# A change to a kernel

A Trainium2 kernel in raw Bass. Each change is traced through the code before it is run; then its result is given, and at the end why.

## The inputs

From the reference program:

~~~python
D_MODEL = 2048
BATCH = 1
SEQ = 256
DEPTH = 1
PLE_DIM = 256
D_FF = 5632
EPS = 1e-6
MLA_HEADS = 8
QK_NOPE = 128
QK_ROPE = 64
QK_HEAD = QK_NOPE + QK_ROPE
V_HEAD = 128
Q_LORA = 512
KV_LORA = 256
ROPE_BASE = 10000.0
Q_BLOCK = 128
MLA_OUT = MLA_HEADS * V_HEAD
MLA_IN = Q_LORA + KV_LORA + QK_ROPE
RWKV_HEAD = 64
RWKV_HEADS = 16
RWKV_DIM = RWKV_HEADS * RWKV_HEAD
DECAY_LORA = 64
AAA_LORA = 64
GATE_LORA = 128
GN_EPS = 64e-5
RWKV_IN = 3 * RWKV_DIM + DECAY_LORA + AAA_LORA + GATE_LORA
D_MIX = MLA_OUT + RWKV_DIM
D_IN = MLA_IN + RWKV_IN
kernel_name = "hymba_mla_rwkv7_macaron_ple"
~~~

The reference program's inputs, by name, type and shape:

~~~text
x: float32 [1, 256, 2048]
p: float32 [1, 1, 256, 256]
norm_ffn1: float32 [1, 2048]
w1_gate: float32 [1, 2048, 5632]
w1_up: float32 [1, 2048, 5632]
w1_down: float32 [1, 5632, 2048]
norm_mix: float32 [1, 2048]
w_in: float32 [1, 2048, 4160]
q_a_norm: float32 [1, 512]
w_q_b: float32 [1, 512, 1536]
kv_a_norm: float32 [1, 256]
w_kv_b: float32 [1, 256, 2048]
q_norm: float32 [1, 192]
k_norm: float32 [1, 192]
mu_shift: float32 [1, 3328]
w0: float32 [1, 1024]
w_w2: float32 [1, 64, 1024]
a0: float32 [1, 1024]
w_a2: float32 [1, 64, 1024]
w_g2: float32 [1, 128, 1024]
k_k: float32 [1, 1024]
k_a: float32 [1, 1024]
r_k: float32 [1, 16, 64]
ln_x_w: float32 [1, 1024]
ln_x_b: float32 [1, 1024]
w_out: float32 [1, 2048, 2048]
norm_ffn2: float32 [1, 2048]
w2_gate: float32 [1, 2048, 5632]
w2_up: float32 [1, 2048, 5632]
w2_down: float32 [1, 5632, 2048]
norm_ple: float32 [1, 2048]
w_ple_gate: float32 [1, 2048, 2048]
w_ple_proj: float32 [1, 256, 2048]
~~~

## The kernel

This version passes the check below. Parts that the changes do not touch are left out, as marked.

~~~python
from contextlib import ExitStack
import numpy as np
import concourse.bass as bass
from concourse import mybir
F32 = mybir.dt.float32
F32R = mybir.dt.float32r
U32 = mybir.dt.uint32
ALU = mybir.AluOpType
ACT = mybir.ActivationFunctionType
X_AXIS = mybir.AxisListType.X
P = 128
SEQ, D, FF, PLE = 256, 2048, 5632, 256
TT = SEQ // P
# ... lines 14 to 17 left out
Q_LORA, KV_LORA = 512, 256
MLA_IN = Q_LORA + KV_LORA + ROPE
RH, RN = 16, 64
# ... lines 21 to 24 left out
EPS, GN_EPS = 1e-6, 64e-5
CHUNK = 64
NCHUNK = SEQ // CHUNK
# ... lines 28 to 41 left out
PROJ = FFN2 + FFN_BLOCKS
GATE = PROJ + 2
BLOCKS = GATE + 16
def block_width(n):
    if WIN <= n < QB:
# ... lines 47 to 53 stand in the diff
    rate = -np.exp(-0.5)
    parts = {
        "ident": s == t,
        "cum_in": rate * (same & (s <= t)),
        "cum_ex": rate * (same & (s < t)),
        "cum_all": rate * ((s // CHUNK) == np.arange(2)[None, :]),
        "mask_b": np.concatenate([-1.0 * (same & (s < t)), same & (s <= t)], 1),
        "mask_k": np.concatenate([same & (s < t), same & (s <= t)], 1),
        "mask_bt": -1.0 * (same & (s > t)),
        "two_heads": (s // RN) == (t // RN),
# ... lines 64 to 80 left out
def hybrid_layer(nc, table, w, out, DEBUG=None):
    where = constant_table()[1]
    ctx = ExitStack()
    with ctx:
# ... lines 85 to 104 left out
        HT = base[0]
# ... lines 106 to 114 left out
        def const(name):
            a, n = where[name]
            return con[:, a:a + n]
# ... lines 118 to 160 left out
        alpha = sb("alpha", [P, TT, 256])
        B_ = sb("B_", [P, TT, 256])
        Kd = sb("Kd", [P, TT, 256])
        R_ = sb("R_", [P, TT, 256])
        vv = sb("vv", [P, TT, 256])
        gg = sb("gg", [P, TT, 256])
        bonus = sb("bonus", [P, TT, 256])
        lnc = sb("lnc", [P, 2, 256])
# ... lines 169 to 171 left out
        X = sb("X", [P, 8, P], at=HT)
        Q = sb("Q", [P, 8, P], at=HT + 4096)
        XT = sb("XT", [P, 8, P])
        AB = sb("AB", [P, 8, 256])
        AK = sb("AK", [P, 8, 256])
        FT = sb("FT", [P, 8, P])
        PCM = sb("PCM", [P, NCHUNK, 2, P])
# ... lines 179 to 181 left out
        U = sb("U", [P, TT, 256])
        S = sb("S", [P, 2, P])
        oo = sb("oo", [P, TT, 256])
        tmp = sb("tmp", [P, TT, 256])
        hsg = sb("hsg", [P, 2, 8])
        wl3 = sb("wl3", [P, 3, 256])
        hsf = sb("hsf", [P, 2, 8])
        pc = sb("pc", [P, 2, NCHUNK])
        base[0] = WHI0
        zz = sb("zz", [P, TT, 3, 256])
        pv3 = sb("pv3", [P, TT, 3, 256])
        gc = sb("gc", [P, 6, 256])
        aa = sb("aa", [P, TT, 256])
        sigw = sb("sigw", [P, TT, 256])
        ggn = sb("ggn", [P, TT, 256])
# ... lines 197 to 203 left out
        bon = sb("bon", [P, TT, 256])
        assert base[0] <= WHI0 + 4 * BLK * (WHI + WLO)
        z_dram = nc.dram_tensor("z_scratch", [SEQ + 1, RWKV_IN], F32, kind="Internal").ap()
        PS = ctx.enter_context(nc.psum_tensor("PS", [P, 8, COLS], F32))
        ident = const("ident")
        def sem(name):
            return ctx.enter_context(nc.semaphore(name))
        ident_loaded, gains_loaded, x_loaded, con_loaded = map(sem, ("ident_loaded", "gains_loaded", "x_loaded", "con_loaded"))
        raw_loaded = [sem(f"raw_loaded{k}") for k in range(RAW)]
        hi_ready, lo_ready, block_used = map(sem, ("hi_ready", "lo_ready", "block_used"))
        gains_turned, banks_read = sem("gains_turned"), sem("banks_read")
        xT_turned, xT_hi_ready, xT_ready = map(sem, ("xT_turned", "xT_hi_ready", "xT_ready"))
        squares, var_ready, rstd_ready = sem("squares"), sem("var_ready"), sem("rstd_ready")
# ... lines 217 to 223 stand in the diff
        lora_mixed, lora_curved, lora_turned, lora_ready = map(sem, ("lora_mixed", "lora_curved", "lora_turned", "lora_ready"))
        lat_squares, lat_turned, lat_hi, lat_ready = map(sem, ("lat_squares", "lat_turned", "lat_hi", "lat_ready"))
        q_evac, kv_evac, q_squares, q_summed, k_squares = map(sem, ("q_evac", "kv_evac", "q_squares", "q_summed", "k_squares"))
        qkn_ready, v4_ready, qk_turned, qT_ready, kT_ready = map(sem, ("qkn_ready", "v4_ready", "qk_turned", "qT_ready", "kT_ready"))
        scored, neg_max, exps, probs_ready, probs_turned = map(sem, ("scored", "neg_max", "exps", "probs_ready", "probs_turned"))
        PT_a, PT_v, attended, head_hi, heads_out = map(sem, ("PT_a", "PT_v", "attended", "head_hi", "heads_out"))
# ... lines 230 to 236 stand in the diff
        y_done, y_ready, w1_done, w1_ready, w2_done, w2_ready = map(
            sem, ("y_done", "y_ready", "w1_done", "w1_ready", "w2_done", "w2_ready"))
        ws_done, u_ready, rs_copied, ds_done, s_ready, ou_done, ou_read = map(
            sem, ("ws_done", "u_ready", "rs_copied", "ds_done", "s_ready", "ou_done", "ou_read"))
        o_ready, o_turned = sem("o_ready"), sem("o_turned")
        proj_evac, p_loaded, p_turned, p_hi, p_ready, gate_ready, y_added, stored = map(
            sem, ("proj_evac", "p_loaded", "p_turned", "p_hi", "p_ready", "gate_ready", "y_added", "stored"))
# ... lines 244 to 247 left out
        def load_block(sp, n, src, it=0):
            kt, c = src.shape[1], src.shape[2]
            if n >= RAW:
                sp.wait_ge(lo_ready, n - RAW + 1 + 12 * it)
            sp.dma_start(raw[:, n % RAW, 0:kt * c].rearrange("p (k c) -> p k c", k=kt), src).then_inc(
                raw_loaded[n % RAW], 16)
        def split_hi(act, n, it=0):
# ... lines 255 to 261 left out
        def split_lo(dve, n, it=0):
# ... lines 263 to 270 left out
        def products(pe, n, hi, lo, kts, banks, cols, first, last, it=0):
            pe.wait_ge(lo_ready, n + 1 + 12 * it)
            wd = cols * len(banks)
            for j, kt in enumerate(kts):
                for t in range(TT):
                    for g in range(len(banks)):
                        acc = PS[:, banks[g][t], 0:cols]
# ... lines 278 to 315 left out
        def h_turn(pe, f, i, it=0):
# ... lines 317 to 323 left out
        def down(pe, f, n, i, it=0):
# ... lines 325 to 346 left out
        def silu(act, f, B, it=0):
# ... lines 348 to 351 left out
        def hT_part_hi(act, f, i, it=0):
# ... lines 353 to 370 left out
        def hidden(dve, f, n, i, it=0):
# ... lines 372 to 377 left out
        def hT_part_lo(dve, f, i, it=0):
# ... lines 379 to 382 left out
        def update_x(dve, n, j, factor, it=0):
# ... lines 384 to 445 left out
        def z_out(act, ci):
# ... lines 447 to 450 left out
            for t in range(TT):
                dst = zl[:, t, :] if ci == 0 else zm[:, t, 0:cols] if ci == 1 else zm[:, t, Q_LORA:MLA_IN] if ci == 2 \
# ... lines 453 to 455 left out
        def act_w_in(act):
            act.wait_ge(rstd_ready, 2)
            for s in range(4 * NCH):
# ... lines 459 to 472 left out
                if s == 25:
                    act.wait_ge(lat_turned, 1)
                    for kt in range(6):
                        dst = hT_hi[:, kt, :] if kt < 4 else kvT_hi[:, kt - 4, :]
# ... lines 477 to 512 left out
        def link(dve, ins, per=0, it=0):
# ... lines 514 to 583 left out
        def pe_mla(pe):
            with pe.Fori(0, HEADS // 4) as it:
# ... lines 586 to 601 left out
                for hh in range(4):
                    acc = PS[:, 2 + hh // 2, (hh % 2) * SEQ:(hh % 2 + 1) * SEQ]
# ... lines 604 to 606 left out
                for k in range(3):
                    pe.wait_ge(probs_ready, 2 * it + (1 if k == 0 else 2))
                    for hh in range(4):
                        src = sc0[:, hh, :] if k == 0 else sc1[:, hh, (k - 1) * P:k * P]
# ... lines 611 to 642 left out
        def dve_mla(dve):
            first, per = links[0], MLA_LINKS
            q4 = q[:, :, :].rearrange("p t (h d) -> p t h d", h=HEADS)
            kv4 = kv[:, :, :].rearrange("p t (h d) -> p t h d", h=HEADS)
            with dve.Fori(0, HEADS // 4) as it:
                def chain(ins):
                    link(dve, ins, per, it)
# ... lines 650 to 659 left out
                for i, (sc, n) in enumerate(((sc0, P), (sc1, SEQ))):
                    dve.wait_ge(scored, 2 * it + i + 1)
                    src = PS[:, 0, :].rearrange("p (h k) -> p h k", h=4) if i == 0 else \
# ... lines 663 to 680 left out
        GROUPS = RH // 4
        def pool_aux(pool):
            pool.wait_ge(con_loaded, 16)
            nc.gpsimd.memset(zeros[:, :], 0.0).then_inc(zero_row, 1)
            pool.wait_ge(zero_row, 1)
# ... lines 686 to 695 left out
            pool.dma_start(mul[:, :], w["mu_shift"][3 * RD:].unsqueeze(0).broadcast_to([P, LORA])).then_inc(lora_loaded, 16)
            pool.dma_start(gqk[:, 0, :], w["q_norm"].unsqueeze(0).broadcast_to([P, QK])).then_inc(gqk_loaded, 16)
            pool.dma_start(gqk[:, 1, :], w["k_norm"].unsqueeze(0).broadcast_to([P, QK])).then_inc(gqk_loaded, 16)
# ... lines 699 to 702 left out
                pool.wait_ge(z_evac, ci + 1)
                c = (ci - 3) * COLS
                pool.dma_start(z_dram[1:SEQ + 1, c:c + COLS].rearrange("(t p) c -> p t c", p=P), zst[:, ci % 2, :, :]).then_inc(
                    z_stored[ci % 2], 16)
# ... lines 707 to 723 stand in the diff
                c = bass.ds(256 * r + k * RD, 256)
                sp.dma_start(zz[:, :, k, :], z_dram[1:SEQ + 1, c].rearrange("(t p) c -> p t c", p=P)).then_inc(group_loaded, 16)
                sp.dma_start(pv3[:, :, k, :], z_dram[0:SEQ, c].rearrange("(t p) c -> p t c", p=P)).then_inc(group_loaded, 16)
                sp.dma_start(gc[:, k, :], w["mu_shift"][c].unsqueeze(0).broadcast_to([P, 256])).then_inc(group_loaded, 16)
            for k, name in enumerate(("k_k", "k_a", "r_k")):
                v = w[name] if name != "r_k" else w[name].rearrange("h n -> (h n)")
                sp.dma_start(gc[:, 3 + k, :], v[cols].unsqueeze(0).broadcast_to([P, 256])).then_inc(group_loaded, 16)
            for k, (m, b) in enumerate((("w_w2", "w0"), ("w_a2", "a0"))):
                sp.dma_start(wl3[0:64, k, :], w[m][:, cols]).then_inc(group_loaded, 16)
                sp.dma_start(wl3[64:65, k, :], w[b][cols].unsqueeze(0)).then_inc(group_loaded, 16)
            sp.dma_start(wl3[:, 2, :], w["w_g2"][:, cols]).then_inc(group_loaded, 16)
        def norm_loads(sp, r):
            for k, name in enumerate(("ln_x_w", "ln_x_b")):
                sp.dma_start(lnc[:, k, :], w[name][bass.ds(256 * r, 256)].unsqueeze(0).broadcast_to([P, 256])).then_inc(norm_loaded, 16)
        def sp_rwkv(sp):
            sp.wait_ge(z_stored[0], 48)
            sp.wait_ge(z_stored[1], 48)
            sp.wait_ge(heads_out, 2)
# ... lines 742 to 754 stand in the diff
            return a.rearrange("p s (b two l) -> p s b two l", two=2, l=l)[:, :, :, 0, :]
        HALF_BANKS = ((6, 4, 5), (7, 2, 3))
        def pe_gates(pe, r, part):
            if part == 0:
                pe.wait_ge(heads_out, 1 + r) if not isinstance(r, int) or r else pe.wait_ge(heads_out, 2)
                pe.wait_ge(group_loaded, LOADS * r + LOADS)
                for k in range(2):
                    for t in range(TT):
                        ins = nc.tensor.matmul(PS[:, k, t * 256:(t + 1) * 256], lora_t[0:65, k, t * P:(t + 1) * P],
                                               wl3[0:65, k, :], start=True, stop=True)
            elif part == 1:
                pe.wait_ge(gates_ready, 2 * r + 2)
                for t in range(TT):
                    nc.tensor.matmul(PS[:, 0, t * 256:(t + 1) * 256], lora_t[:, 2, t * P:(t + 1) * P], wl3[:, 2, :],
                                     start=True, stop=True)
                    ins = nc.tensor.matmul(PS[:, 1, t * 256:(t + 1) * 256], const("cum_in"), sigw[:, t, :], start=True, stop=True)
            else:
                pe.wait_ge(exps_ready, 5 * r + 3)
                for t in range(TT):
                    nc.tensor.matmul(PS[:, 0, t * 256:(t + 1) * 256], const("cum_ex"), sigw[:, t, :], start=True, stop=True)
                    for pr in range(2):
                        ins = nc.tensor.matmul(PS[:, 1, pr * 4 + 2 * t:pr * 4 + 2 * t + 2], sigw[:, t, pr * P:(pr + 1) * P],
                                               const("cum_all"), start=True, stop=True)
            ins.then_inc(lora_out, 1)
        def systems(lo=0, hi=8):
            return [(s, s // 4, (s // 2) % 2, s % 2) for s in range(lo, hi)]
        def pe_scores(pe, r):
            for k, src in enumerate((alpha, B_, Kd, R_)):
# ... lines 783 to 785 left out
                for pr in range(2):
                    for t in range(TT):
                        ins = nc.tensor.transpose(PS[:, k, (2 * pr + t) * P:(2 * pr + t + 1) * P],
                                                  src[:, t, pr * P:(pr + 1) * P], ident)
                ins.then_inc(turned, 1)
            pe.wait_ge(AR_a, 3 * r + 3)
            pe.wait_ge(AR_v, 3 * r + 3)
            if not isinstance(r, int):
                pe.wait_ge(ou_read, r)
            for s, t, pr, par in systems():
                ins = nc.tensor.matmul(PS[:, 4 + s // 2, (s % 2) * 256:(s % 2 + 1) * 256], BTm[:, par, pr, t * P:(t + 1) * P],
                                       ART[:, pr, t, :, :], start=True, stop=True)
                if s % 2:
                    ins.then_inc(ab_done, 1)
            for s, t, pr, par in systems():
                ins = nc.tensor.matmul(PS[:, s // 2, (s % 2) * 256:(s % 2 + 1) * 256], KTm[:, par, pr, t * P:(t + 1) * P],
                                       ART[:, pr, t, :, :], start=True, stop=True)
                if s % 2:
                    ins.then_inc(ak_done, 1)
            for s, t, pr, par in systems():
                if s % 4 == 0:
                    pe.wait_ge(ab_ready, 4 * r + s // 4 + 1)
                ins = nc.tensor.matmul(PS[:, 4 + s // 4, (s % 4) * P:(s % 4 + 1) * P], ART[:, pr, t, 0, :],
# ... lines 809 to 845 stand in the diff
            for s, t, pr, par in systems():
                ins = nc.tensor.matmul(PS[:, 6 + t, (s % 4) * P:(s % 4 + 1) * P], X[:, s, :], Y[:, 2 * (s // 2):2 * (s // 2) + 2, :],
                                       start=True, stop=True)
            ins.then_inc(w2_done, 1)
            pe.wait_ge(w1_ready, r + 1)
            for c in range(NCHUNK):
                t, rows = c // 2, slice((c % 2) * CHUNK, (c % 2 + 1) * CHUNK)
                pe.wait_ge(s_ready, 4 * r + c + 1)
                for pr in range(2):
                    ins = nc.tensor.matmul(PS[:, 4, pr * P:(pr + 1) * P], W1T[:, pr, t, :], S[:, pr, :], start=True, stop=True)
                ins.then_inc(ws_done, 1)
                if c:
                    pe.wait_ge(rs_copied, 4 * r + c)
# ... lines 859 to 882 stand in the diff
            ins.then_inc(o_turned, 1)
        def pe_rwkv(pe):
# ... lines 885 to 897 stand in the diff
        def act_gates(act, r, part):
            act.wait_ge(lora_out, 3 * r + part + 1)
            if part == 0:
                for k, dst in enumerate((sigw, aa)):
                    nc.scalar.activation(dst[:, :, :], tiles(PS[:, k, :]), ACT.Sigmoid).then_inc(gates_ready, 1)
            elif part == 1:
                nc.scalar.activation(ggn[:, :, :], tiles(PS[:, 0, :]), ACT.Copy).then_inc(exps_ready, 1)
                nc.scalar.activation(pinv[:, :, :], tiles(PS[:, 1, :]), ACT.Exp, scale=-1.0).then_inc(exps_ready, 1)
                nc.scalar.activation(pin[:, :, :], tiles(PS[:, 1, :]), ACT.Exp).then_inc(exps_ready, 1)
            else:
# ... lines 908 to 913 stand in the diff
            for par in range(2):
                rows = slice(par * RN, (par + 1) * RN)
# ... lines 916 to 935 stand in the diff
            act.wait_ge(y_done, r + 1)
# ... lines 937 to 943 stand in the diff
                wt = W2[:, t, :].rearrange("p (a b c) -> p a b c", a=2, b=2)
                for par in range(2):
                    ins = nc.scalar.activation(wt[:, :, par, :], own_half(PS[:, 6 + t, :], par), ACT.Copy)
                ins.then_inc(w2_ready, 1)
            for c in range(NCHUNK):
                rows = slice((c % 2) * CHUNK, (c % 2 + 1) * CHUNK)
                act.wait_ge(ws_done, 8 * r + 2 * c + 2)
                nc.scalar.activation(oo[rows, c // 2, :], PS[rows, 5, 0:256], ACT.Copy).then_inc(rs_copied, 1)
        def act_out(act, r):
            act.wait_ge(o_turned, r + 1)
            nc.scalar.activation(xT_hi[:, bass.ds(2 * r + HEADS, 2), :], PS[:, 0, :].rearrange("p (a s) -> p a s", a=2),
                                 ACT.Copy).then_inc(head_hi, 1)
        def act_rwkv(act):
# ... lines 957 to 977 stand in the diff
            def chain(ins):
                link(dve, ins, *loop)
            def tt(o, a, b, op):
# ... lines 981 to 1040 stand in the diff
                                    const("mask_bt").unsqueeze(1).broadcast_to([P, 4, P]), ALU.mult).then_inc(ft_ready, 1)
                dve.wait_ge(xinit, 2 * r + 2)
                dve.wait_ge(ft_ready, 2 * r + 2)
                dve.wait_ge(ab_ready, 4 * r + 4)
# ... lines 1045 to 1054 stand in the diff
                            if not (k and last):
# ... lines 1056 to 1069 stand in the diff
                    else:
                        chain(ins)
                dve.wait_ge(w2_ready, 2 * r + 2)
                for c in range(NCHUNK):
                    rows = slice((c % 2) * CHUNK, (c % 2 + 1) * CHUNK)
                    dve.wait_ge(ws_done, 8 * r + 2 * c + 1)
# ... lines 1076 to 1111 stand in the diff
                                f32(xT_hi[:, bass.ds(2 * r + HEADS, 2), :]), ALU.subtract).then_inc(heads_out, 1)
            v.memset(BTm[:, :, :, :], 0.0)
            v.memset(KTm[:, :, :, :], 0.0)
            chain(v.memset(Q[:, :, :], 0.0))
# ... lines 1116 to 1139 stand in the diff
        @block.sync
        def _(sp):
            sp.dma_start(ident, table[:, 0:P]).then_inc(ident_loaded, 16)
            for k, (name, n) in enumerate((("norm_ffn1", 16), ("norm_mix", 16), ("norm_ffn2", 16), ("norm_ple", 16),
                                           ("q_a_norm", 4), ("kv_a_norm", 2))):
# ... lines 1145 to 1148 left out
            def ffn_loads(B, g, u, d):
# ... lines 1150 to 1152 left out
                def downs(n, rows, it=0):
                    for j in range(4):
                        load_block(sp, n + j, w[d].rearrange("(k p) n -> p k n", p=P)[:, rows, j * COLS:(j + 1) * COLS], it)
                up_or_gate(g, B, slice(0, COLS))
                up_or_gate(u, B + 4, slice(0, COLS))
# ... lines 1158 to 1188 left out
        def _(pool):
# ... lines 1190 to 1197 left out
        def _(pe):
# ... lines 1199 to 1238 left out
        def _(act):
# ... lines 1240 to 1289 left out
        def _(dve):
# ... lines 1291 to 1353 left out
~~~

## The check

Each version is built for the chip and then run in the instruction-level simulator with its race detector on. The run must end, and the outputs must be finite and agree with the reference within bounds. A version can fail by a data race, a semaphore race, a deadlock, NaN or inf, wrong values, a read of memory that it has not written, or a refusal by the build. The simulator fills memory that was never written with NaN and refuses most reads of bytes that still belong to an earlier tile. The race detector takes semaphore waits and drains, with what follows from them, as order. Queue order serves between TensorE's matmuls and transposes, except in the row-tile case below; on another engine it does not order a compute instruction's write after an earlier compute instruction's read, whatever the distance. It also counts as data races, when nothing orders them, two engines on one PSUM bank and 32-partition quadrant, reads included; two matmuls from different row tiles of one tiling mode into one bank and quadrant; and two Pool instructions in which different Q7 cores both read or both write the same 16 partitions, the cores being counted from each operand's start partition. A wait on an engine's compute instruction covers its earlier compute instructions. Most reads of SBUF or PSUM bytes last written under another tensor's name are refused, padding included.

## Change 1, to the kernel above

~~~diff
--- before.py
+++ after.py
@@ -47,7 +47,7 @@
         return 4 * WIN_CHUNKS[(n - WIN) // 4][1]
     return BLK
 LEVELS = (1, 2, 4, 8, 16, 32)
-MLA_LINKS, RWKV_LINKS = 7, 28
+MLA_LINKS, RWKV_LINKS, POOL_LINKS = 7, 17, 6
 def constant_table():
     s, t = np.arange(P)[:, None], np.arange(P)[None, :]
     same = (s // CHUNK) == (t // CHUNK)
@@ -217,7 +217,7 @@
         qk_var, qk_rstd = sem("qk_var"), sem("qk_rstd")
         silu_ready, h_ready, h_turned, hT_hi_ready, hT_ready = map(
             sem, ("silu_ready", "h_ready", "h_turned", "hT_hi_ready", "hT_ready"))
-        vec, act_chain, zero_row = sem("vec"), sem("act_chain"), sem("zero_row")
+        vec, pool_chain, zero_row = sem("vec"), sem("pool_chain"), sem("zero_row")
         z_evac, lora_stored, zero_stored = sem("z_evac"), sem("lora_stored"), sem("zero_stored")
         z_stored = [sem(f"z_stored{k}") for k in range(2)]
         lora_loaded, gqk_loaded = sem("lora_loaded"), sem("gqk_loaded")
@@ -230,7 +230,9 @@
         group_loaded, norm_loaded, lora_out, gates_ready, exps_ready = map(
             sem, ("group_loaded", "norm_loaded", "lora_out", "gates_ready", "exps_ready"))
         kk_var, kk_pow, out_var, out_pow = map(sem, ("kk_var", "kk_pow", "out_var", "out_pow"))
-        front_ready, handed, turned, AR_a, AR_v = map(sem, ("front_ready", "handed", "turned", "AR_a", "AR_v"))
+        front_ready, v_handed, handed, turned, AR_a, AR_v = map(
+            sem, ("front_ready", "v_handed", "handed", "turned", "AR_a", "AR_v"))
+        shift_ready, PCM_ready, out_centred = sem("shift_ready"), sem("PCM_ready"), sem("out_centred")
         ab_done, ak_done, ft_done, ab_ready, ak_ready, ft_ready = map(
             sem, ("ab_done", "ak_done", "ft_done", "ab_ready", "ak_ready", "ft_ready"))
         xinit, inv_q, inv_qs, inv_x, inv_ready = map(sem, ("xinit", "inv_q", "inv_qs", "inv_x", "inv_ready"))
@@ -707,17 +709,58 @@
             for k in range(2):
                 pool.wait_ge(qk_var, k + 1)
                 power(ssq[:, k, :, :].rearrange("p t h -> p (t h)"), "minus_half", qk_rstd)
-            def kk_norm(r):
+            pool_rwkv(pool)
+        bonus_ready = sem("bonus_ready")
+        def bc_t(a):
+            return a.unsqueeze(1).broadcast_to([P, TT, 256])
+        def by_head(a):
+            return a.rearrange("p t (h n) -> p (t h) n", n=RN)
+        def per_head(a):
+            return a.unsqueeze(2).broadcast_to([P, 8, RN])
+        def pool_rwkv(pool):
+            g = nc.gpsimd
+            steps = [0, 0, 0]
+            def tt(o, a, b, op):
+                steps[0] += 1
+                g.tensor_tensor(o, a, b, op).then_inc(pool_chain, 1)
+                pool.wait_ge(pool_chain, steps[0] + steps[1] * steps[2] if steps[1] else steps[0])
+            def shift(r):
+                pool.wait_ge(group_loaded, LOADS * r + LOADS)
+                tt(pv3[:, :, :, :], pv3[:, :, :, :], zz[:, :, :, :], ALU.subtract)
+                tt(pv3[:, :, :, :], pv3[:, :, :, :], gc[:, 0:3, :].unsqueeze(1).broadcast_to([P, TT, 3, 256]), ALU.mult)
+                g.tensor_tensor(zz[:, :, :, :], zz[:, :, :, :], pv3[:, :, :, :], ALU.add).then_inc(shift_ready, 1)
                 pool.wait_ge(kk_var, r + 1)
                 power(hsf[:, 0, :], "half", kk_pow)
-            def out_factor(r):
+            def chunk_decay(r):
+                pool.wait_ge(exps_ready, 5 * r + 5)
+                g.tensor_tensor(PCM[:, :, :, :], const("two_heads").unsqueeze(1).unsqueeze(1).broadcast_to([P, NCHUNK, 2, P]),
+                                pc[:, :, :].rearrange("p a c -> p c a").unsqueeze(3).broadcast_to([P, NCHUNK, 2, P]),
+                                ALU.mult).then_inc(PCM_ready, 1)
+            def finish(r):
+                o_ = oo[:, :, :]
                 pool.wait_ge(out_var, r + 1)
                 power(hsg[:, 1, :], "minus_half", out_pow)
-            kk_norm(0)
+                pool.wait_ge(out_pow, r + 1)
+                pool.wait_ge(norm_loaded, 32 * r + 32)
+                tt(by_head(o_), by_head(o_), per_head(hsg[:, 1, :]), ALU.mult)
+                tt(o_, o_, bc_t(lnc[:, 0, :]), ALU.mult)
+                tt(o_, o_, bc_t(lnc[:, 1, :]), ALU.add)
+                tt(o_, o_, bonus[:, :, :], ALU.add)
+                g.tensor_tensor(o_, o_, gg[:, :, :], ALU.mult).then_inc(o_ready, 1)
+            shift(0)
+            chunk_decay(0)
+            first = steps[0]
             with pool.Fori(0, GROUPS - 1) as it:
-                kk_norm(it + 1)
-                out_factor(it)
-            out_factor(GROUPS - 1)
+                steps[1:] = [POOL_LINKS, it]
+                shift(it + 1)
+                pool.wait_ge(s_ready, 4 * it + 4)
+                chunk_decay(it + 1)
+                pool.wait_ge(handed, 2 * it + 2)
+                finish(it)
+            assert steps[0] - first == POOL_LINKS, steps[0] - first
+            steps[:] = [first + POOL_LINKS * (GROUPS - 1), 0, 0]
+            pool.wait_ge(handed, 2 * GROUPS)
+            finish(GROUPS - 1)
         def rwkv_loads(sp, r):
             cols = bass.ds(256 * r, 256)
             for k in range(3):
@@ -742,13 +785,14 @@
             rwkv_loads(sp, 0)
             norm_loads(sp, 0)
             with sp.Fori(0, GROUPS - 1) as it:
-                sp.wait_ge(handed, 3 * it + 3)
+                sp.wait_ge(v_handed, it + 1)
                 sp.wait_ge(front_ready, 4 * it + 4)
                 rwkv_loads(sp, it + 1)
                 sp.wait_ge(heads_out, 3 + it)
                 norm_loads(sp, it + 1)
         LOADS = 16 * (9 + 3 + 4 + 1)
         INV = LEVELS[1:]
+        EARLY, LATER = (0, 1), (2, 3, 4)
         def odd_cols(a, l):
             return a.rearrange("p s (b two l) -> p s b two l", two=2, l=l)[:, :, :, 1, :]
         def even_cols(a, l):
@@ -809,37 +853,44 @@
                                        BTm[:, par, pr, t * P:(t + 1) * P], start=True, stop=True)
                 if s % 4 == 3:
                     ins.then_inc(ft_done, 1)
-        def pe_inverse(pe, r, nxt):
-            for n, l in enumerate(INV):
+        def pe_inverse(pe, r, levels, nxt):
+            for n in levels:
                 for h in range(2):
                     pe.wait_ge(inv_ready, 20 * r + (2 if n == 0 else 4 * n + 2 * h))
                     for s, *_ in systems(4 * h, 4 * h + 4):
                         ins = nc.tensor.matmul(PS[:, HALF_BANKS[h][0], (s % 4) * P:(s % 4 + 1) * P], FT[:, s, :], X[:, s, :],
                                                start=True, stop=True)
                     ins.then_inc(inv_q, 1)
-                if nxt is not None and 1 <= n <= 3:
-                    pe_gates(pe, nxt, n - 1)
+                if nxt is not None and n in LATER:
+                    pe_gates(pe, nxt, n - LATER[0])
                 for h in range(2):
+                    if (n, h) == (0, 1):
+                        pe.wait_ge(ak_ready, 4 * r + 4)
                     pe.wait_ge(inv_qs, 10 * r + 2 * n + h + 1)
                     for s, *_ in systems(4 * h, 4 * h + 4):
                         ins = nc.tensor.matmul(PS[:, HALF_BANKS[h][1], (s % 4) * P:(s % 4 + 1) * P], XT[:, s, :], Q[:, s, :],
                                                start=True, stop=True)
                     ins.then_inc(inv_x, 1)
-                    if l != INV[-1]:
+                    if n < len(INV) - 1:
                         for s, *_ in systems(4 * h, 4 * h + 4):
                             ins = nc.tensor.matmul(PS[:, HALF_BANKS[h][2], (s % 4) * P:(s % 4 + 1) * P], Q[:, s, :], XT[:, s, :],
                                                    start=True, stop=True)
                         ins.then_inc(inv_x, 1)
-        def pe_state(pe, r):
+        def own_tokens(pe, t):
+            for s, _, pr, par in systems(4 * t, 4 * t + 4):
+                ins = nc.tensor.matmul(PS[:, 6 + t, (s % 4) * P:(s % 4 + 1) * P], AB[:, s, P:256], U[:, t, pr * P:(pr + 1) * P],
+                                       start=False, stop=s % 4 == 3)
+            ins.then_inc(ou_done, 1)
+        def pe_state(pe, r, nxt):
             pe.wait_ge(ak_ready, 4 * r + 4)
-            pe.wait_ge(handed, 3 * r + 3)
+            pe.wait_ge(v_handed, r + 1)
             for s, t, pr, par in systems():
-                ins = nc.tensor.matmul(PS[:, 3 * t, (s % 4) * P:(s % 4 + 1) * P], AK[:, s, 0:P], vv[:, t, pr * P:(pr + 1) * P],
+                ins = nc.tensor.matmul(PS[:, 6 + t, (s % 4) * P:(s % 4 + 1) * P], AK[:, s, 0:P], vv[:, t, pr * P:(pr + 1) * P],
                                        start=True, stop=True)
             ins.then_inc(y_done, 1)
             pe.wait_ge(inv_ready, 20 * r + 20)
             for s, t, pr, par in systems():
-                ins = nc.tensor.matmul(PS[:, 1 + t, (s % 4) * P:(s % 4 + 1) * P], alpha[:, t, pr * P:(pr + 1) * P], X[:, s, :],
+                ins = nc.tensor.matmul(PS[:, 4 + t, (s % 4) * P:(s % 4 + 1) * P], alpha[:, t, pr * P:(pr + 1) * P], X[:, s, :],
                                        start=True, stop=True)
             ins.then_inc(w1_done, 1)
             pe.wait_ge(y_ready, 2 * r + 2)
@@ -859,24 +910,29 @@
                 for pr in range(2):
                     ins = nc.tensor.matmul(PS[:, 5, pr * P:(pr + 1) * P], ART[:, pr, t, 1, :], S[:, pr, :], start=True, stop=True)
                 ins.then_inc(ws_done, 1)
-                pe.wait_ge(u_ready, 4 * r + c + 1)
+                if c == 0 and nxt is not None:
+                    pe.wait_ge(exps_ready, 5 * nxt + 5)
                 if c < NCHUNK - 1:
-                    if c == 0:
-                        pe.wait_ge(w2_ready, 2 * r + 2)
                     for pr in range(2):
                         cc = slice(pr * P, (pr + 1) * P)
-                        nc.tensor.matmul(PS[:, 6, cc], B_[rows, t, cc], U[rows, t, cc], start=True, stop=False)
-                        ins = nc.tensor.matmul(PS[:, 6, cc], Kd[rows, t, cc], vv[rows, t, cc], start=False, stop=True)
+                        nc.tensor.matmul(PS[:, pr, 0:P], ident, S[:, pr, :], start=True, stop=False)
+                        nc.tensor.matmul(PS[:, pr, 0:P], Kd[rows, t, cc], vv[rows, t, cc], start=False, stop=False)
+                    pe.wait_ge(u_ready, 4 * r + c + 1)
+                    for pr in range(2):
+                        cc = slice(pr * P, (pr + 1) * P)
+                        ins = nc.tensor.matmul(PS[:, pr, 0:P], B_[rows, t, cc], U[rows, t, cc], start=False, stop=True)
                     ins.then_inc(ds_done, 1)
-            pe.wait_ge(s_ready, 4 * r + 4)
-            for s, t, pr, par in systems():
-                acc, cc = PS[:, 6 + t, (s % 4) * P:(s % 4 + 1) * P], slice(pr * P, (pr + 1) * P)
-                nc.tensor.matmul(acc, AB[:, s, P:256], U[:, t, cc], start=True, stop=False)
-                ins = nc.tensor.matmul(acc, AK[:, s, P:256], vv[:, t, cc], start=False, stop=True)
-            ins.then_inc(ou_done, 1)
+                if c < 2:
+                    pe.wait_ge(w2_ready, 2 * r + c + 1)
+                    for s, t_, pr, par in systems(4 * c, 4 * c + 4):
+                        nc.tensor.matmul(PS[:, 6 + c, (s % 4) * P:(s % 4 + 1) * P], AK[:, s, P:256],
+                                         vv[:, c, pr * P:(pr + 1) * P], start=s % 4 == 0, stop=False)
+                if c == 2:
+                    own_tokens(pe, 0)
+            pe.wait_ge(u_ready, 4 * r + 4)
+            own_tokens(pe, 1)
         def pe_out(pe, r):
             pe.wait_ge(o_ready, r + 1)
-            pe.wait_ge(ak_ready, 4 * r + 8) if not isinstance(r, int) else None
             for pr in range(2):
                 for t in range(TT):
                     ins = nc.tensor.transpose(PS[:, 0, (2 * pr + t) * P:(2 * pr + t + 1) * P], oo[:, t, pr * P:(pr + 1) * P], ident)
@@ -885,13 +941,15 @@
             for part in range(3):
                 pe_gates(pe, 0, part)
             pe_scores(pe, 0)
+            pe_inverse(pe, 0, EARLY, None)
             with pe.Fori(0, GROUPS - 1) as it:
-                pe_inverse(pe, it, it + 1)
-                pe_state(pe, it)
+                pe_inverse(pe, it, LATER, it + 1)
+                pe_state(pe, it, it + 1)
                 pe_scores(pe, it + 1)
+                pe_inverse(pe, it + 1, EARLY, None)
                 pe_out(pe, it)
-            pe_inverse(pe, GROUPS - 1, None)
-            pe_state(pe, GROUPS - 1)
+            pe_inverse(pe, GROUPS - 1, LATER, None)
+            pe_state(pe, GROUPS - 1, None)
             pe_out(pe, GROUPS - 1)
         def tiles(a):
             return a.rearrange("p (t c) -> p t c", t=TT)
@@ -908,6 +966,10 @@
                 nc.scalar.activation(pex[:, :, :], tiles(PS[:, 0, :]), ACT.Exp).then_inc(exps_ready, 1)
                 nc.scalar.activation(pc[:, :, :], PS[:, 1, 0:8].rearrange("p (a c) -> p a c", a=2), ACT.Exp).then_inc(exps_ready, 1)
         def act_scores(act, r, before):
+            if before is not None:
+                act.wait_ge(ou_done, 2 * before + 2)
+            act.wait_ge(bonus_ready, r + 1)
+            nc.scalar.activation(vv[:, :, :], zz[:, :, 2, :], ACT.Copy).then_inc(v_handed, 1)
             act.wait_ge(turned, 4 * r + 1)
             nc.scalar.activation(ART[:, :, :, 0, :], PS[:, 0, :].rearrange("p (a t c) -> p a t c", a=2, t=TT), ACT.Copy).then_inc(AR_a, 1)
             act.wait_ge(turned, 4 * r + 2)
@@ -916,20 +978,21 @@
                 nc.scalar.activation(BTm[rows, par, :, :], PS[rows, 1, :].rearrange("p (a c) -> p a c", a=2), ACT.Copy).then_inc(AR_a, 1)
             for dst in (X, XT):
                 nc.scalar.activation(dst[:, :, :], ident.unsqueeze(1).broadcast_to([P, 8, P]), ACT.Copy).then_inc(xinit, 1)
+        def act_hand_over(act, r, before):
             if before is not None:
                 act.wait_ge(o_ready, before + 1)
-            for dst, src in ((gg, ggn[:, :, :]), (bonus, bon[:, :, :]), (vv, zz[:, :, 2, :])):
-                act.wait_ge(bonus_ready, r + 1)
-                nc.scalar.activation(dst[:, :, :], src, ACT.Copy).then_inc(handed, 1)
-        def act_inverse(act, r, nxt):
-            for n, l in enumerate(INV):
+            for dst, src in ((gg, ggn), (bonus, bon)):
+                nc.scalar.activation(dst[:, :, :], src[:, :, :], ACT.Copy).then_inc(handed, 1)
+        def act_inverse(act, r, levels, nxt):
+            for n in levels:
+                l = INV[n]
                 for h in range(2):
                     act.wait_ge(inv_q, 10 * r + 2 * n + h + 1)
                     nc.scalar.activation(odd_cols(Q[:, 4 * h:4 * h + 4, :], l),
                                          odd_cols(PS[:, HALF_BANKS[h][0], :].rearrange("p (s c) -> p s c", s=4), l),
                                          ACT.Copy).then_inc(inv_qs, 1)
-                if nxt is not None and 1 <= n <= 3:
-                    act_gates(act, nxt, n - 1)
+                if nxt is not None and n in LATER:
+                    act_gates(act, nxt, n - LATER[0])
         def own_half(bank, par):
             return bank.rearrange("p (a b c) -> p a b c", a=2, b=2)[:, :, par, par * RN:(par + 1) * RN]
         def act_state(act, r):
@@ -937,7 +1000,7 @@
             for t in range(TT):
                 yt = Y[:, 4 * t:4 * t + 4, :].rearrange("p (a b) c -> p a b c", b=2)
                 for par in range(2):
-                    ins = nc.scalar.activation(yt[:, :, par, :], own_half(PS[:, 3 * t, :], par), ACT.Copy)
+                    ins = nc.scalar.activation(yt[:, :, par, :], own_half(PS[:, 6 + t, :], par), ACT.Copy)
                 ins.then_inc(y_ready, 1)
             act.wait_ge(w2_done, r + 1)
             for t in range(TT):
@@ -957,21 +1020,18 @@
             for part in range(3):
                 act_gates(act, 0, part)
             act_scores(act, 0, None)
+            act_hand_over(act, 0, None)
+            act_inverse(act, 0, EARLY, None)
             with act.Fori(0, GROUPS - 1) as it:
-                act_inverse(act, it, it + 1)
+                act_inverse(act, it, LATER, it + 1)
                 act_state(act, it)
                 act_scores(act, it + 1, it)
+                act_inverse(act, it + 1, EARLY, None)
+                act_hand_over(act, it + 1, it)
                 act_out(act, it)
-            act_inverse(act, GROUPS - 1, None)
+            act_inverse(act, GROUPS - 1, LATER, None)
             act_state(act, GROUPS - 1)
             act_out(act, GROUPS - 1)
-        bonus_ready = sem("bonus_ready")
-        def bc_t(a):
-            return a.unsqueeze(1).broadcast_to([P, TT, 256])
-        def by_head(a):
-            return a.rearrange("p t (h n) -> p (t h) n", n=RN)
-        def per_head(a):
-            return a.unsqueeze(2).broadcast_to([P, 8, RN])
         def dve_rwkv(dve):
             v = nc.vector
             loop = [0, 0]
@@ -981,60 +1041,51 @@
                 chain(v.tensor_tensor(o, a, b, op))
             def front(r, step):
                 r_, k_, v_ = zz[:, :, 0, :], zz[:, :, 1, :], zz[:, :, 2, :]
-                if step == 0:
-                    dve.wait_ge(group_loaded, LOADS * r + LOADS)
-                    tt(pv3[:, :, :, :], pv3[:, :, :, :], zz[:, :, :, :], ALU.subtract)
-                elif step == 1:
-                    tt(pv3[:, :, :, :], pv3[:, :, :, :], gc[:, 0:3, :].unsqueeze(1).broadcast_to([P, TT, 3, 256]), ALU.mult)
-                elif step == 2:
-                    tt(zz[:, :, :, :], zz[:, :, :, :], pv3[:, :, :, :], ALU.add)
-                elif step == 3:
+                if step == 1:
+                    dve.wait_ge(shift_ready, r + 1)
                     tt(kk[:, :, :], k_, bc_t(gc[:, 3, :]), ALU.mult)
                     tt(tmn[:, :, :], kk[:, :, :], kk[:, :, :], ALU.mult)
                     v.reduce_sum(hsf[:, 0, :], by_head(tmn[:, :, :]), axis=X_AXIS).then_inc(kk_var, 1)
-                elif step == 4:
+                elif step == 2:
                     dve.wait_ge(kk_pow, r + 1)
                     chain(v.tensor_scalar(hsf[:, 0, :], hsf[:, 0, :], 1e-12, None, ALU.max))
                     chain(v.reciprocal(hsf[:, 0, :], hsf[:, 0, :]))
                     tt(by_head(kk[:, :, :]), by_head(kk[:, :, :]), per_head(hsf[:, 0, :]), ALU.mult)
-                elif step == 5:
+                elif step == 3:
                     dve.wait_ge(gates_ready, 2 * r + 2)
                     chain(v.scalar_tensor_tensor(tmn[:, :, :], aa[:, :, :], -1.0, bc_t(gc[:, 4, :]), ALU.add, ALU.mult))
                     chain(v.scalar_tensor_tensor(k2[:, :, :], tmn[:, :, :], 1.0, k_, ALU.add, ALU.mult))
                     tt(bb[:, :, :], kk[:, :, :], aa[:, :, :], ALU.mult)
-                elif step == 6:
+                elif step == 4:
                     tt(tmn[:, :, :], r_, k2[:, :, :], ALU.mult)
                     tt(tmn[:, :, :], tmn[:, :, :], bc_t(gc[:, 5, :]), ALU.mult)
-                elif step == 7:
+                elif step == 5:
                     chain(v.reduce_sum(hsf[:, 1, :], by_head(tmn[:, :, :]), axis=X_AXIS))
                     v.tensor_tensor(bon[:, :, :].rearrange("p t (h n) -> p t h n", n=RN), v_.rearrange("p t (h n) -> p t h n", n=RN),
                                     hsf[:, 1, :].rearrange("p (t h) -> p t h", t=TT).unsqueeze(3).broadcast_to([P, TT, 4, RN]),
                                     ALU.mult).then_inc(bonus_ready, 1)
-            STEPS = 8
+            STEPS = 6
             def with_decay(r):
                 dve.wait_ge(exps_ready, 5 * r + 5)
                 for o, a, b in ((alpha, pex, kk), (B_, bb, pinv), (Kd, pinv, k2)):
                     v.tensor_tensor(o[:, :, :], a[:, :, :], b[:, :, :], ALU.mult).then_inc(front_ready, 1)
                 v.tensor_tensor(R_[:, :, :], pin[:, :, :], zz[:, :, 0, :], ALU.mult).then_inc(front_ready, 1)
-                tt(PCM[:, :, :, :], const("two_heads").unsqueeze(1).unsqueeze(1).broadcast_to([P, NCHUNK, 2, P]),
-                   pc[:, :, :].rearrange("p a c -> p c a").unsqueeze(3).broadcast_to([P, NCHUNK, 2, P]), ALU.mult)
             def joins(l, k, n):
                 return const(f"join{l}")[:, 64 * k:64 * k + 64].rearrange("p (b l) -> p b l", l=l).unsqueeze(1).broadcast_to(
                     [P, n, 64 // l, l]).bitcast(U32)
-            def scores(r, before):
+            def scores(r):
                 dve.wait_ge(turned, 4 * r + 3)
                 for par in range(2):
                     rows = slice(par * RN, (par + 1) * RN)
                     v.tensor_copy(KTm[rows, par, :, :], PS[rows, 2, :].rearrange("p (a c) -> p a c", a=2)).then_inc(AR_v, 1)
                 dve.wait_ge(turned, 4 * r + 4)
                 v.tensor_copy(ART[:, :, :, 1, :], PS[:, 3, :].rearrange("p (a t c) -> p a t c", a=2, t=TT)).then_inc(AR_v, 1)
-                for dst, mask, done, ready, b0 in ((AB, "mask_b", ab_done, ab_ready, 4), (AK, "mask_k", ak_done, ak_ready, 0)):
+                def masked(dst, mask, done, ready, b0):
                     for g in range(4):
                         dve.wait_ge(done, 4 * r + g + 1)
                         v.tensor_tensor(dst[:, 2 * g:2 * g + 2, :], PS[:, b0 + g, :].rearrange("p (s c) -> p s c", s=2),
                                         const(mask).unsqueeze(1).broadcast_to([P, 2, 256]), ALU.mult).then_inc(ready, 1)
-                    if before is not None:
-                        out_norm(before, 0 if dst is AB else 1)
+                masked(AB, "mask_b", ab_done, ab_ready, 4)
                 for g in range(2):
                     dve.wait_ge(ft_done, 2 * r + g + 1)
                     v.tensor_tensor(FT[:, 4 * g:4 * g + 4, :], PS[:, 4 + g, :].rearrange("p (s c) -> p s c", s=4),
@@ -1045,10 +1096,11 @@
                 v.memset(gate_step[:, 2:3], 0.0)
                 v.copy_predicated(odd_cols(X[:, :, :], 1), joins(1, 0, 8), odd_cols(AB[:, :, 0:P], 1)).then_inc(inv_ready, 1)
                 v.copy_predicated(even_cols(XT[:, :, :], 1), joins(1, 1, 8), even_cols(FT[:, :, :], 1)).then_inc(inv_ready, 1)
-            def inverse(r, nxt):
-                for n, l in enumerate(INV):
+                masked(AK, "mask_k", ak_done, ak_ready, 0)
+            def inverse(r, levels, nxt, before):
+                for n in levels:
+                    l, last = INV[n], n == len(INV) - 1
                     for h in range(2):
-                        last = l == INV[-1]
                         dve.wait_ge(inv_x, 18 * r + 4 * n + (h + 1 if last else 2 * h + 2))
                         v.memset(gate_step[:, h:h + 1], 0.0)
                         for k, (dst, cols_) in enumerate(((X, odd_cols), (XT, even_cols))):
@@ -1056,14 +1108,16 @@
                                 src = PS[:, HALF_BANKS[h][1 + k], :].rearrange("p (s c) -> p s c", s=4)
                                 v.copy_predicated(cols_(dst[:, 4 * h:4 * h + 4, :], l), joins(l, k, 4),
                                                   cols_(src, l)).then_inc(inv_ready, 1)
-                        if nxt is not None and 2 * n + h < STEPS:
-                            front(nxt, 2 * n + h)
+                        if nxt is not None:
+                            front(nxt, 2 * (n - LATER[0]) + h)
+                        if before is not None and (n, h) == (0, 0):
+                            out_centre(before)
             def state(r):
                 v.memset(S[:, :, :], 0.0).then_inc(s_ready, 1)
                 dve.wait_ge(w1_done, r + 1)
                 for par in range(2):
                     rows = slice(par * RN, (par + 1) * RN)
-                    src = PS[rows, 1:3, :].rearrange("p t (a q c) -> p a t q c", a=2, q=2)[:, :, :, par, :]
+                    src = PS[rows, 4:6, :].rearrange("p t (a q c) -> p a t q c", a=2, q=2)[:, :, :, par, :]
                     ins = v.tensor_copy(W1T[rows, :, :, :], src)
                     if par:
                         ins.then_inc(w1_ready, 1)
@@ -1076,36 +1130,28 @@
                     v.scalar_tensor_tensor(U[rows, c // 2, :], PS[rows, 4, 0:256], -1.0, W2[rows, c // 2, :],
                                            ALU.mult, ALU.subtract).then_inc(u_ready, 1)
                     if c < NCHUNK - 1:
+                        if c == 0:
+                            dve.wait_ge(PCM_ready, r + 1)
                         dve.wait_ge(ds_done, 3 * r + c + 1)
-                        sv = S[:, :, :]
-                        tt(sv, sv, PS[:, 6, 0:256].rearrange("p (a c) -> p a c", a=2), ALU.add)
-                        v.tensor_tensor(sv, sv, PCM[:, c, :, :], ALU.mult).then_inc(s_ready, 1)
+                        v.tensor_tensor(S[:, :, :], PS[:, 0:2, 0:P], PCM[:, c, :, :],
+                                        ALU.mult).then_inc(s_ready, 1)
             def add_inner(r):
-                dve.wait_ge(ou_done, r + 1)
                 dve.wait_ge(rs_copied, 4 * r + 4)
                 for t in range(TT):
+                    dve.wait_ge(ou_done, 2 * r + t + 1)
                     for par in range(2):
                         o = oo[:, t, :].rearrange("p (a b c) -> p a b c", a=2, b=2)[:, :, par, :]
                         ins = v.tensor_tensor(o, o, own_half(PS[:, 6 + t, :], par), ALU.add)
                 ins.then_inc(ou_read, 1)
                 dve.wait_ge(ou_read, r + 1)
-            def out_norm(r, part):
+            def out_centre(r):
                 o_ = oo[:, :, :]
-                if part == 0:
-                    chain(v.reduce_sum(hsg[:, 0, :], by_head(o_), axis=X_AXIS))
-                    chain(v.tensor_scalar(hsg[:, 0, :], hsg[:, 0, :], 1.0 / RN, None, ALU.mult))
-                    tt(by_head(o_), by_head(o_), per_head(hsg[:, 0, :]), ALU.subtract)
-                    tt(tmp[:, :, :], o_, o_, ALU.mult)
-                    chain(v.reduce_sum(hsg[:, 1, :], by_head(tmp[:, :, :]), axis=X_AXIS))
-                    v.tensor_scalar(hsg[:, 1, :], hsg[:, 1, :], 1.0 / RN, GN_EPS, ALU.mult, ALU.add).then_inc(out_var, 1)
-                else:
-                    dve.wait_ge(out_pow, r + 1)
-                    dve.wait_ge(norm_loaded, 32 * r + 32)
-                    tt(by_head(o_), by_head(o_), per_head(hsg[:, 1, :]), ALU.mult)
-                    tt(o_, o_, bc_t(lnc[:, 0, :]), ALU.mult)
-                    tt(o_, o_, bc_t(lnc[:, 1, :]), ALU.add)
-                    tt(o_, o_, bonus[:, :, :], ALU.add)
-                    v.tensor_tensor(o_, o_, gg[:, :, :], ALU.mult).then_inc(o_ready, 1)
+                chain(v.reduce_sum(hsg[:, 0, :], by_head(o_), axis=X_AXIS))
+                chain(v.tensor_scalar(hsg[:, 0, :], hsg[:, 0, :], 1.0 / RN, None, ALU.mult))
+                tt(by_head(o_), by_head(o_), per_head(hsg[:, 0, :]), ALU.subtract)
+                tt(tmp[:, :, :], o_, o_, ALU.mult)
+                chain(v.reduce_sum(hsg[:, 1, :], by_head(tmp[:, :, :]), axis=X_AXIS))
+                v.tensor_scalar(hsg[:, 1, :], hsg[:, 1, :], 1.0 / RN, GN_EPS, ALU.mult, ALU.add).then_inc(out_var, 1)
             def out_lo(r):
                 dve.wait_ge(head_hi, 3 + r)
                 v.tensor_tensor(xT_lo[:, bass.ds(2 * r + HEADS, 2), :], PS[:, 0, :].rearrange("p (a s) -> p a s", a=2),
@@ -1116,24 +1162,25 @@
             for step in range(STEPS):
                 front(0, step)
             with_decay(0)
-            scores(0, None)
+            scores(0)
+            inverse(0, EARLY, None, None)
             first = links[0]
             with dve.Fori(0, GROUPS - 1) as it:
                 loop[:] = [RWKV_LINKS, it]
-                inverse(it, it + 1)
+                inverse(it, LATER, it + 1, None)
                 state(it)
                 with_decay(it + 1)
                 add_inner(it)
-                scores(it + 1, it)
+                scores(it + 1)
+                inverse(it + 1, EARLY, None, it)
                 out_lo(it)
             assert links[0] - first == RWKV_LINKS, links[0] - first
             links[0] = first + RWKV_LINKS * (GROUPS - 1)
             loop[:] = [0, 0]
-            inverse(GROUPS - 1, None)
+            inverse(GROUPS - 1, LATER, None, None)
             state(GROUPS - 1)
             add_inner(GROUPS - 1)
-            out_norm(GROUPS - 1, 0)
-            out_norm(GROUPS - 1, 1)
+            out_centre(GROUPS - 1)
             out_lo(GROUPS - 1)
         def cols_of(name, c, n, k0, k1):
             return w[name].rearrange("(k p) n -> p k n", p=P)[:, k0:k1, c:c + n]
~~~

### Trace

1. Hunks in order.
 - Constants: `RWKV_LINKS` 28 to 17, new `POOL_LINKS` 6.
 - Semaphores: `act_chain` leaves; `pool_chain`, `v_handed`, `shift_ready`, `PCM_ready`, `out_centred` enter.
 - Pool: new `pool_rwkv` with shift, `PCM` and the output tail.
 - SP: waits on `v_handed`.
 - PE: inverse split into EARLY and LATER; y in banks 6,7; w1 in 4,5; state sum in banks 0,1; `own_tokens`; `pe_out` loses its `ak_ready` wait.
 - ACT: `vv` copied in `act_scores`, `gg`/`bonus` in `act_hand_over`.
 - DVE: six front steps, AK mask after the first inverse level, `out_centre`.

2. DVE link count per trip. Front: step 1 gives 2, step 2 gives 3, step 3 gives 3, step 4 gives 2, step 5 gives 1, together 11. `state` keeps one `chain`. `out_centre` gives 5. 11+1+5 = 17, as the assertion asks. LATER (2,3,4) with h gives steps 0..5, so every front step runs.

3. Pool count. `shift` has 2 `tt`, `finish` has 4: 6. `first` = 2. Trip `it`, k-th wait is 2+k+6·it: 3 on trip 0, 15 at the start of trip 2. After three trips steps[0] is 2+18 = 20, and the last `finish` waits 21..24. The counts agree.

4. New Pool operands. All are SBUF tensors from partition 0 with at most three free dims: `pv3` [P,2,3,256], `PCM` [P,4,2,128]. No PSUM is touched. `power` is defined in left-out lines, so its scope cannot be read. `LOADS`, `by_head`, `bonus_ready` are bound before the block bodies run.

5. Does Pool read finished data? `shift` waits `group_loaded` 272(r+1), and the RAW steps are chained. DVE step 1 waits `shift_ready` r+1. `finish` waits `out_var`, its own `out_pow`, `norm_loaded` 32r+32 and `handed` 2r+2; `handed` totals 8 = 2·GROUPS.

6. `pc`: ACT writes it for group it+1 in level 4 of trip `it`; is Pool's read for group `it` ordered first? For it ≥ 1, `finish(it-1)` follows `chunk_decay(it)` on Pool, and ACT waited `o_ready` it in `act_hand_over`. For it = 0, Pool's `shift(1)` raises `shift_ready` to 2 after `chunk_decay(0)`. DVE waits for it at (2,1), before `inv_ready` reaches the 16 that PE wants at n = 4, and ACT's part 2 follows PE's `lora_out`. Ordered.

7. `PCM`: Pool overwrites after `s_ready` 4it+4, meaning the memset and three updates are finished. DVE reads after `PCM_ready` r+1. Closed both ways.

8. `vv`: ACT overwrites after `ou_done` 2·before+2. `own_tokens` adds one per t, 2 per group, and the second comes last in `pe_state`. PE reads after `v_handed` r+1. SP reloads `zz` after `v_handed` it+1 and `front_ready` 4it+4; the remaining readers (Pool shift, DVE front) precede these.

9. `bonus`, `gg`: overwritten after `o_ready` before+1, Pool's last read. `bon` rewritten by DVE in trip it: ACT's copy precedes `act_out(it-1)`, whose `head_hi` DVE's `out_lo` waited. On trip 0, `act_hand_over(0, None)` precedes the `inv_qs` increments behind `inv_x`.

10. Inverse banks. h=0 uses 6,4,5; h=1 uses 7,2,3. The AK mask now reads banks 0..3 late. Could PE's h=1 product hit bank 2 while DVE reads it? `if (n, h) == (0, 1): pe.wait_ge(ak_ready, 4 * r + 4)` stands before it. The same wait covers bank 0 for `pe_out`, replacing the removed `ak_ready` 4it+8 exactly, since r is it+1. `inv_ready` totals 2+16+2 = 20; the waits at n=1 are 4 and 6, as incremented.

11. State banks. y goes to 6,7: PE has waited all ten `inv_qs`, so ACT's reads are over. w1 goes to 4,5 after `inv_ready` 20r+20, and DVE reads `PS[rows, 4:6]` before `w1_ready`. w2 goes to 6,7 after `y_ready` 2r+2.

12. Banks 0,1 for S. In the loop, gate part 2 is read there by ACT; PE waits `exps_ready` 5·nxt+5 at c=0. Last group: bank 0 was read by ACT and DVE in output 2; `s_ready` 13 comes after `out_lo(2)` on DVE, which waited `head_hi`. Bank 1's last reader was the AK mask. Next transposes into banks 0,1 need `alpha` and `B_` of the next group, written after `state` on DVE; the wait in `pe_scores` is in left-out lines, which the change leaves alone.

13. Row tiles. The `ident` matmul uses 128 rows, then `Kd` and `B_` use 64 rows in the same bank. Is that the forbidden pair? The race rule names different row tiles of one tiling mode; 128 rows is another mode. Rows 0..63 (c=0) and 64..127 (c=1) are one mode, but between them come `ds_done`, DVE's update and `s_ready` 4r+2, waited by PE. No unordered pair of that kind.

14. Written bits. For S, each bank starts with `start=True` and only one group is open in it. For banks 6,7, `start=s % 4 == 0` clears the bank; the other three slots find clear bits and overwrite, as the Trainium skill's PSUM page describes for groups at disjoint columns. `own_tokens` then adds. These starts wait `w2_ready` 2r+c+1, so ACT has read w2. `own_tokens(0)` comes at c=2 after `u_ready` 4r+3; `own_tokens(1)` after 4r+4.

15. Values. Old: (S + B·U + Kd·v)·PCM. New: the bank holds ident·S + Kd·v + B·U, times PCM. Same sum. Each chunk update overwrites S only after `ds_done` 3r+c+1, covering PE's reads.

16. `add_inner` reads bank 6 at `ou_done` 2r+1 and bank 7 at 2r+2, while PE's remaining writes go to 7 then none. `pe_scores` waits `ou_read` before reusing 4..7.

17. Deadlock. ACT waits `o_ready` it+1 after EARLY. Pool's `finish(it)` needs `out_var` from DVE at (0,0) of EARLY and `handed` 2it+2 from earlier. Neither needs ACT past that point. Pool's earlier waits on `kk_var`, `s_ready` 4it+4 and `exps_ready` are met in LATER and state. PE's `o_ready` wait also comes after EARLY. No cycle.

18. Weighing: the counts, bank moves and handovers close. The riskiest new access is the state sum in banks 0,1 mixing a 128-row product with 64-row ones; `s_ready` closes its chunk-to-chunk order and `exps_ready` 5·nxt+5 closes the bank against ACT. Residual risk lies in left-out helpers such as `power`. The forecast is a pass.

Verdict before the run: it passes the check (chance of passing: 80 in 100).

### Result

The version passed the check.

## Why change 1 passed

A near version failed with a data race:

~~~text
PsumBankConflict: PSUM bank conflict (core 0): Activation READ(PS) and the earlier PE WRITE(PS) both use PSUM bank 0, partitions 0-31, and nothing orders them: the earlier instruction is PE instruction #4648 and engine Activation is only synchronized with PE instructions through #4639.
Prior Instruction I-2945 :  PE Matmult wait:S[v_handed]>=R[PE_tmp_2820] out=[dt.float32@PS_set:[[4096, 128], [1, 128]]] in=[dt.float32@vv_102_set:[[512, 128], [1, 128]], dt.float32@AK_113_set:[[2048, 128], [1, 128]]] start_tensor_calc=True stop_tensor_calc=True tile_size=(128, 128) tile_position=(0, 0) 
[cut]
~~~

From that version to this one (the hunks that bear on the fault; 3 others are left out):

~~~diff
--- before.py
+++ after.py
@@ -880,16 +880,16 @@
             for s, _, pr, par in systems(4 * t, 4 * t + 4):
                 ins = nc.tensor.matmul(PS[:, 6 + t, (s % 4) * P:(s % 4 + 1) * P], AB[:, s, P:256], U[:, t, pr * P:(pr + 1) * P],
-                                       start=False, stop=True)
+                                       start=False, stop=s % 4 == 3)
             ins.then_inc(ou_done, 1)
-        def pe_state(pe, r):
+        def pe_state(pe, r, nxt):
             pe.wait_ge(ak_ready, 4 * r + 4)
             pe.wait_ge(v_handed, r + 1)
             for s, t, pr, par in systems():
-                ins = nc.tensor.matmul(PS[:, 3 * t, (s % 4) * P:(s % 4 + 1) * P], AK[:, s, 0:P], vv[:, t, pr * P:(pr + 1) * P],
+                ins = nc.tensor.matmul(PS[:, 6 + t, (s % 4) * P:(s % 4 + 1) * P], AK[:, s, 0:P], vv[:, t, pr * P:(pr + 1) * P],
                                        start=True, stop=True)
             ins.then_inc(y_done, 1)
             pe.wait_ge(inv_ready, 20 * r + 20)
             for s, t, pr, par in systems():
-                ins = nc.tensor.matmul(PS[:, 1 + t, (s % 4) * P:(s % 4 + 1) * P], alpha[:, t, pr * P:(pr + 1) * P], X[:, s, :],
+                ins = nc.tensor.matmul(PS[:, 4 + t, (s % 4) * P:(s % 4 + 1) * P], alpha[:, t, pr * P:(pr + 1) * P], X[:, s, :],
                                        start=True, stop=True)
             ins.then_inc(w1_done, 1)
@@ -911,13 +911,15 @@
                     ins = nc.tensor.matmul(PS[:, 5, pr * P:(pr + 1) * P], ART[:, pr, t, 1, :], S[:, pr, :], start=True, stop=True)
                 ins.then_inc(ws_done, 1)
+                if c == 0 and nxt is not None:
+                    pe.wait_ge(exps_ready, 5 * nxt + 5)
                 if c < NCHUNK - 1:
                     for pr in range(2):
                         cc = slice(pr * P, (pr + 1) * P)
-                        nc.tensor.matmul(PS[:, 0, cc], ident, S[:, pr, :], start=True, stop=False)
-                        nc.tensor.matmul(PS[:, 0, cc], Kd[rows, t, cc], vv[rows, t, cc], start=False, stop=False)
+                        nc.tensor.matmul(PS[:, pr, 0:P], ident, S[:, pr, :], start=True, stop=False)
+                        nc.tensor.matmul(PS[:, pr, 0:P], Kd[rows, t, cc], vv[rows, t, cc], start=False, stop=False)
                     pe.wait_ge(u_ready, 4 * r + c + 1)
                     for pr in range(2):
                         cc = slice(pr * P, (pr + 1) * P)
-                        ins = nc.tensor.matmul(PS[:, 0, cc], B_[rows, t, cc], U[rows, t, cc], start=False, stop=True)
+                        ins = nc.tensor.matmul(PS[:, pr, 0:P], B_[rows, t, cc], U[rows, t, cc], start=False, stop=True)
                     ins.then_inc(ds_done, 1)
                 if c < 2:
@@ -943,10 +945,10 @@
             with pe.Fori(0, GROUPS - 1) as it:
                 pe_inverse(pe, it, LATER, it + 1)
-                pe_state(pe, it)
+                pe_state(pe, it, it + 1)
                 pe_scores(pe, it + 1)
                 pe_inverse(pe, it + 1, EARLY, None)
                 pe_out(pe, it)
             pe_inverse(pe, GROUPS - 1, LATER, None)
-            pe_state(pe, GROUPS - 1)
+            pe_state(pe, GROUPS - 1, None)
             pe_out(pe, GROUPS - 1)
         def tiles(a):
@@ -999,5 +1001,5 @@
                 yt = Y[:, 4 * t:4 * t + 4, :].rearrange("p (a b) c -> p a b c", b=2)
                 for par in range(2):
-                    ins = nc.scalar.activation(yt[:, :, par, :], own_half(PS[:, 3 * t, :], par), ACT.Copy)
+                    ins = nc.scalar.activation(yt[:, :, par, :], own_half(PS[:, 6 + t, :], par), ACT.Copy)
                 ins.then_inc(y_ready, 1)
             act.wait_ge(w2_done, r + 1)
~~~

The easiest place to break is PSUM banks 0 and 1, where ACT reads the next group's gates. `act_inverse` runs `act_gates(act, nxt, n - LATER[0])`, so part 2 at n = 4 comes after both n = 4 `inv_qs` increments. PE's last `inv_qs` wait therefore does not cover ACT's reads of `PS[:, 0, :]` and `PS[:, 1, 0:8]`.

The near version then wrote y's t = 0 half to `PS[:, 3 * t, ...]`, bank 0, after only `ak_ready` and `v_handed`. Its message names that PE write (`AK`, `vv`, `wait:S[v_handed]`) against an ACT read of bank 0. The cut message does not print the ACT instruction; likely it is the `pex` Exp.

Here y goes to `PS[:, 6 + t, ...]`, whose ACT readers all ten `inv_qs` cover. In the loop, banks 0 and 1 are reused for S only after `pe.wait_ge(exps_ready, 5 * nxt + 5)`.

In the kernel before the change, gates ran at n = 1 to 3, so the n = 4 `inv_qs` wait covered them.

The deciding rule, that two engines on one bank and quadrant must be ordered, reads included, stands in the check, the message and the Trainium skill's PSUM page. The near version also started two S groups in bank 0. By that page the second start clears the first group's bits; as wrong sums this is not run. One bank per `pr` avoids it.

On a chip. No chip run of this version is shown, and a pass in the simulator leaves that open.

The trace in hindsight. Step 11 decided it: it moves y to banks 6 and 7 and closes them; step 12 names ACT's gate part 2 in banks 0 and 1 and gives `exps_ready` 5·nxt+5 for S. Neither says that part 2 now follows the last `inv_qs`, which is why y in bank 0 after only `ak_ready` and `v_handed` is exposed.

Step 16 is false in "PE's remaining writes go to 7 then none": the next group's `pe_scores` transposes follow into banks 0 to 3, with no printed `ou_read` wait before them. Its conclusion for banks 6 and 7 stands.

Step 4 (`power`) and step 12 (the wait before the transposes) rested on left-out lines. The pass settles both doubts for the simulator, and also the row-tile question of step 13.

To carry over. When work on another engine is moved later than the semaphore increment that used to cover its PSUM reads, recheck each following write to those banks and find a wait that covers the moved reads themselves.
